# A change to a kernel

A Trainium2 kernel in raw Bass. Each change is traced through the code before it is run; then its result is given, and at the end why.

## The inputs

From the reference program:

~~~python
D_MODEL = 1024
BATCH = 1
SEQ = 128
DEPTH = 2
DEC_BATCH = 1
DEC_SEQ = 256
PAST_LEN = 128
GRID_W = 64
N_EVEN = (DEPTH + 1) // 2
N_ODD = DEPTH // 2
NORM_EPS = 1e-6
ROPE_BASE = 10000.0
HA = 4
DKA = 128
DVA = 128
GLA_CHUNK = 16
HB = 4
DKB = 128
DVB = 128
MLSTM_CHUNK = 64
HQ_C = 8
HKV_C = 2
G_C = HQ_C // HKV_C
HD_C = 64
WINDOW = 128
BAND_BLOCK = 128
H_D = 8
D_CQ = 384
D_C = 256
NOPE = 64
ROPE = 32
VD = 64
Q_BLOCK = 128
D_FF = -(-8 * D_MODEL // (3 * 256)) * 256
MIX_EVEN = HA * DVA + HB * DVB
MIX_ODD = HQ_C * HD_C + H_D * VD
EVEN_SPLITS = (HA * DKA, HA * DKA, HA * DKA, HA * DVA, HA * DVA, HB * DKB, HB * DKB, HB * DVB, HB * DVB, 4 * HB)
ODD_SPLITS = (HQ_C * HD_C, HKV_C * HD_C, HKV_C * HD_C, D_CQ, D_C, ROPE)
P_EVEN = sum(EVEN_SPLITS)
P_ODD = sum(ODD_SPLITS)
F32 = jnp.float32
kernel_name = 'hybrid_diffusion_prefix_trunk_step'
~~~

The reference program's inputs, by name, type and shape:

~~~text
x_prompt: float32 [1, 128, 1024]
x_sample: float32 [1, 256, 1024]
state_hgrn: float32 [1, 1, 2, 4, 128, 128]
state_mlstm_c: float32 [1, 1, 2, 4, 128, 128]
state_mlstm_n: float32 [1, 1, 2, 4, 128]
state_mlstm_m: float32 [1, 1, 2, 4]
cache_swa_k: float32 [1, 1, 128, 2, 64]
cache_swa_v: float32 [1, 1, 128, 2, 64]
cache_mla_ckv: float32 [1, 1, 128, 256]
cache_mla_krope: float32 [1, 1, 128, 32]
c: float32 [1, 1024]
c_ctx: float32 [1024]
w_in_even: float32 [1, 1024, 4624]
hgrn_lower_bounds: float32 [2, 2, 512]
hgrn_norm_g: float32 [1, 128]
mlstm_gate_bias: float32 [1, 4, 4]
mlstm_norm_g: float32 [1, 128]
w_out_even: float32 [1, 1024, 1024]
w_in_odd: float32 [1, 1024, 1440]
swa_sink: float32 [1, 8]
mla_q_norm_g: float32 [1, 384]
mla_w_uq: float32 [1, 384, 768]
mla_kv_norm_g: float32 [1, 256]
mla_w_uk: float32 [1, 256, 512]
mla_w_uv: float32 [1, 256, 512]
w_out_odd: float32 [1, 1024, 1024]
ada_w: float32 [2, 1024, 6144]
ada_b: float32 [2, 6144]
norm1_g: float32 [2, 1024]
norm2_g: float32 [2, 1024]
ffn_w1: float32 [2, 1024, 2816]
ffn_w3: float32 [2, 1024, 2816]
ffn_w2: float32 [2, 2816, 1024]
final_norm_g: float32 [1024]
~~~

## The kernel

This version passes the check below. Parts that the changes do not touch are left out, as marked.

~~~python
from contextlib import ExitStack
import numpy as np
import concourse.bass as bass
from concourse import mybir
F32 = mybir.dt.float32
F32R = mybir.dt.float32r
BF16 = mybir.dt.bfloat16
I32 = mybir.dt.int32
ALU = mybir.AluOpType
ACT = mybir.ActivationFunctionType
AX = mybir.AxisListType
P = 128
# ... lines 13 to 15 left out
TL = 256
T = TC + TL
# ... lines 18 to 25 left out
TK = T + P
BIG = 1e30
TURN_LAG, VALUE_LAG = 2, 3
PR = 3
# ... lines 30 to 41 left out
for _name, _k in (("ident", 128), ("ones", 128), ("levels", 8 * 128),
# ... lines 43 to 45 left out
NCONST = _n
# ... lines 47 to 50 left out
NALL = _n
def shape_constants():
    out = np.zeros((P, NALL), np.float32)
# ... lines 54 to 56 left out
    put("ident", np.eye(P, dtype=np.float32))
    put("ones", np.ones((P, P), np.float32))
    pos = np.arange(TL)
    rows, cols = (pos // 64).astype(np.float32), (pos % 64).astype(np.float32)
    for name, d, n in (("swa", 64, 2), ("mla", 32, 4)):
        ax, half = d // 2, d // 4
        inv = (10000.0 ** (-np.arange(0, ax, 2, dtype=np.float32) / ax)).astype(np.float32)
        cos, sin = np.zeros((d, TL), np.float32), np.zeros((d, TL), np.float32)
        turn = np.zeros((d, d), np.float32)
        for a, at in ((0, rows), (1, cols)):
# ... lines 67 to 92 left out
VADA, VADA_UP = ADA_PLACES["ffn0"], 12
VADA_AT_UP = {3 + 3 * n // 2: n for n in range(VADA_UP)}
VADA_AT_DOWN = {n: VADA_UP + n for n in range(VADA - VADA_UP)}
def ada_units(place):
    at = 0
    for name, n in ADA_PLACES.items():
        if name == place:
# ... lines 100 to 105 stand in the diff
    add = lambda name, n, kt, cols, first=0: units.extend((name, first + i, kt, cols) for i in range(n))
    def ada(place, first=0, end=None):
        units.extend((f"ada{n // 24}", n % 24, 2, 1024) for n in ada_units(place)[first:end])
    ada("start", 0, 6)
    add("in0", 1, DT, 256)
    ada("start", 6)
    add("in0", 5, DT, 256, 1)
# ... lines 113 to 151 left out
def build(nc, I, O):
    units = plan_units()
    RAW, SPLIT = 3, 2
    number = {(n, i): u for u, (n, i, _, _) in enumerate(units)}
    native = [n.startswith("ada") for n, _, _, _ in units]
    split_units = [u for u in range(len(units)) if not native[u]]
    split_index = {u: s for s, u in enumerate(split_units)}
    native_index = {u: s for s, u in enumerate(u for u in range(len(units)) if native[u])}
    ctx = ExitStack()
    with ctx:
        def sb(name, shape, dt=F32):
            return ctx.enter_context(nc.sbuf_tensor(name, shape, dt))
        def sem(name):
            return ctx.enter_context(nc.semaphore(name))
        X = sb("X", [P, DT, T])
        h_hi = sb("h_hi", [P, DT, T], F32R)
        h_lo = sb("h_lo", [P, DT, T], F32R)
        raw = [sb(f"raw{i}", [P, 2048]) for i in range(RAW)]
        w_hi = [sb(f"w_hi{i}", [P, 2048], F32R) for i in range(SPLIT)]
        w_lo = [sb(f"w_lo{i}", [P, 2048], F32R) for i in range(SPLIT)]
        const = sb("const", [P, NCONST])
        vec = sb("vec", [P, NROWS])
        ada_b_col = sb("ada_b_col", [P, 96])
        cond = sb("cond", [P, DT, 32])
        ada_row = sb("ada_row", [P, 2, 256])
        mod = sb("mod", [P, 2, 48, 2])
        gain = sb("gain", [P, 4, DT, 2])
        lb = sb("lb", [P, 8])
        oml = sb("oml", [P, 8])
        bound_exp = sb("bound_exp", [P, 3, 8])
        row_in = sb("row_in", [1, 32])
        rowb = sb("rowb", [P, 32])
        m0_col = sb("m0_col", [4, 2])
        sq = sb("sq", [P, 2, T])
# ... lines 186 to 192 stand in the diff
                return [phase.enter_context(nc.sbuf_tensor(n, s, dt)) for n, s, dt in tensors]
        xtok, vec_rows, ada_rows = overlay([
            ("xtok", [P, NCH, D], F32), ("vec_rows", [P, P], F32), ("ada_rows", [96, P], F32)])
        HB = [P, H, T]
        (q, PFSI, kf, kb, SF, PX, Qd, Kd, Am, S0, C0, va, vb, ga, E67, qm, km, tot, cols) = overlay(
            [("q", HB, F32), ("PFSI", [P, 2, H, T], F32)] + [(n, HB, F32) for n in ("kf", "kb", "SF", "PX", "Qd", "Kd")]
            + [("Am", [P, NCH, H, P], F32), ("S0", [P, 2, H, P], F32), ("C0", [P, 2, H, P + 1], F32),
               ("va", [P, NCH, 512], F32), ("vb", [P, NCH, H, P + 1], F32), ("ga", [P, NCH, 512], F32),
               ("E67", [P, 2, 512], F32), ("qm", HB, F32), ("km", HB, F32), ("tot", [P, 2, H], F32),
               ("cols", [P, 40], F32)])
        PF, SI = PFSI[:, 0], PFSI[:, 1]
        (const_odd, qc, kT, vt, cqf, ckvf, cq_hi, cq_lo, ckv_hi, ckv_lo, kr4, qn, qr, kn, vm, krr, rt, pr, pT,
         cin_k, cin_c, cin_r, ident_r, band_r, out_k, out_c, out_r, st) = overlay([
            ("const_odd", [P, NALL - NCONST], F32), ("qc", [P, 4, T], F32), ("kT", [P, TK], F32), ("vt", [P, 4, P], F32), ("cqf", [P, 3, T], F32),
# ... lines 207 to 213 stand in the diff
        _, x_hi, x_lo = overlay([("below", [P, 22848], F32), ("x_hi", [P, 2048], F32R), ("x_lo", [P, 2048], F32R)])
        u_hi, u_lo, sa, uf, vada_raw = overlay([
            ("u_hi", [P, FT, T], F32R), ("u_lo", [P, FT, T], F32R), ("sa", [P, 2, T], F32), ("uf", [P, 2, T], F32),
            ("vada_raw", [P, 2, 2048], F32)])
        y_all = vada_raw[:].rearrange("p a b -> p (a b)")
        y_tok = y_all[:, 0:NCH * D].rearrange("p (c e) -> p c e", c=NCH)
        y_g = y_all[:, NCH * D:NCH * D + D]
        y_rstd = sq[:, 0, 0:NCH]
        def cst(name):
            a, k = CONSTS[name]
            return const[:, a:a + k] if a < NCONST else const_odd[:, a - NCONST:a - NCONST + k]
        ident, ones = cst("ident"), cst("ones")
# ... lines 226 to 256 left out
        two_banks = [ctx.enter_context(nc.psum_tensor(f"banks{i}", [P, 1024], F32)) for i in range(4)]
        bank = [two_banks[i // 2][:, i % 2 * 512:i % 2 * 512 + 512] for i in range(8)]
        class Ring:
# ... lines 260 to 263 left out
            def fill(self, pe, key):
                m = self.at[key] = len(self.at)
                if m >= self.n:
                    pe.wait_ge(self.free[m % self.n], m // self.n)
                return self.places[self.banks[m % self.n]]
# ... lines 269 to 279 left out
        score = Ring("score", [0, 1], two_banks)
# ... lines 281 to 283 left out
        S = {}
# ... lines 285 to 299 left out
        signal("roped", "cq_sq", "cq_rstd", "cq_t", "cqhi", "cq_ready", "ckv_ready", "cache_ready", "odd_sent",
               "neg_max", "p_ready", "pv_hi", "masks_ready")
# ... lines 302 to 304 left out
        pieces = {u: (2 if n.startswith("up") else 6 if n == "uq" else 3 if n == "out1" else 4 if n == "in1" and i < 2 else 1)
                  for u, (n, i, _, _) in enumerate(units)}
# ... lines 307 to 315 left out
        def mix_part(h, tile):
            kind, part, j = tile
            base = 0 if kind == "swa" else 4
# ... lines 319 to 324 left out
            mm.then_inc(S["half_used"], 1)
        jobs = []
        for kind in ("swa", "mla"):
            jobs += [(kind, "ctx", (2 * g, 2 * g + 1), 0, 0, P) for g in range(2)]
            jobs += [(kind, "lat", (j,), t, P, T) for j in range(4) for t in (1, 2)]
        job_tile = [(kind, part, pairs[0] // 2 if part == "ctx" else pairs[0]) for kind, part, pairs, _, _, _ in jobs]
        ends = [(n == 0 or job_tile[n - 1] != job_tile[n], n == len(jobs) - 1 or job_tile[n + 1] != job_tile[n])
# ... lines 332 to 339 stand in the diff
        ring_place = {s: n % SPLIT for n, s in enumerate(ring_units)}
        former = {s: ring_units[n - SPLIT] for n, s in enumerate(ring_units) if n >= SPLIT}
        def high(s):
            return w_hi[ring_place[s]] if s in ring_place else x_hi
        def low_part(s):
            return w_lo[ring_place[s]] if s in ring_place else x_lo
        lo_need = [0]
# ... lines 347 to 349 left out
        def _(pe):
# ... lines 351 to 353 left out
            def three(out, terms, first=True, last=True):
                for j, (s_hi, s_lo, m_hi, m_lo) in enumerate(terms):
# ... lines 356 to 367 left out
            def features(key, u, c, k_tiles=DT, x=(h_hi, h_lo), n=T):
                out = dense.fill(pe, key)[:, 0:n]
# ... lines 370 to 374 left out
            def first_features(keys, u, ready, first=0, end=DT):
                if first == 0:
                    first_outs[:] = [dense.fill(pe, key)[:, 0:T] for key in keys]
                for k in range(first, end):
                    unit_ready(u, k)
                    pe.wait_ge(S["h_ready"], ready + k + 1)
                    for i, out in enumerate(first_outs):
# ... lines 382 to 386 left out
            def tokens(key, u, c, n, chunk, k_tiles=DT, x=(h_hi, h_lo), out=None, more=False, last=True):
                bk = dense.fill(pe, key) if out is None else out[0]
# ... lines 389 to 394 left out
                for j, (s_hi, s_lo, m_hi, m_lo) in enumerate(terms):
# ... lines 396 to 404 left out
            def half_rows(j):
                u, i = number[("in0", j)], j % 2
                for c in range(NCH):
                    if i == 0:
                        halves_out[c] = dense.fill(pe, ("in0v", j // 2, c))
# ... lines 410 to 423 left out
            def turn(ring, key, parts):
                bk = ring.fill(pe, key)
                for at, src in parts:
                    rows, cols = src.shape
                    tr = pe.transpose(bk[0:cols, at:at + rows], src, const[0:rows, 0:rows])
                tr.then_inc(ring.done, 1)
            def strips(out, i, w):
                for k in range(2):
                    for g in range(4):
                        mm = pe.matmul(out[32 * g:32 * g + 32, 0:256], cond[:, 2 * i + k, :], w[:, k, 256 * g:256 * g + 256],
                                       start=i == 0 and k == 0, stop=i == 3 and k == 1, skip_group_check=True)
# ... lines 435 to 449 left out
            def columns_to(end):
                while columns_made[0] < end:
# ... lines 452 to 454 left out
                    for j in range(2):
                        tr = pe.transpose(out[:, j * P:j * P + P], ada_row[:, p % 2, j * P:j * P + P], ident)
                    tr.then_inc(adas.done, 1)
# ... lines 458 to 548 left out
            def level(i):
                pe.wait_ge(S["level_ready"], i + 1)
                for c in range(NCH):
                    out = misc.fill(pe, ("level", i, c))
                    k_side, q_side = (km, q) if i == 0 else (Kd, Qd)
                    for h in range(H):
                        mm = pe.matmul(out[:, h * P:(h + 1) * P], k_side[:, h, c * P:(c + 1) * P],
                                       q_side[:, h, c * P:(c + 1) * P], start=h == 0, stop=h == H - 1,
                                       skip_group_check=True)
                    mm.then_inc(misc.done, 1)
            def gate_step(j):
# ... lines 560 to 570 left out
                elif j == 9:
# ... lines 572 to 574 left out
                    for d, tri, order in ((0, tri_f, (0, 1, 2)), (1, tri_b, (0, 2, 1))):
                        for i, c in enumerate(order):
                            o = out[:, (c * 2 + d) * 4:(c * 2 + d) * 4 + 4]
                            if i == 2:
                                pe.matmul(o, ones, LF[:, order[1], d, :], start=False, stop=False,
                                          skip_group_check=True)
                            mm = pe.matmul(o, tri, LF[:, c, d, :], start=d == 0 and c == 0, stop=True,
                                           skip_group_check=True)
# ... lines 583 to 591 left out
            def hgrn_end(j):
# ... lines 593 to 596 left out
                elif j == 15:
                    for i, c in enumerate((0, 0, 1, 2)):
                        misc.was_read(pe, ("kfin", i))
                        out = misc.fill(pe, ("kv", i))
                        for h in range(H):
                            mm = pe.matmul(out[:, h * P:(h + 1) * P], kt4[i][:, h * P:(h + 1) * P],
                                           va[:, c, h * P:(h + 1) * P], start=h == 0, stop=h == H - 1,
                                           skip_group_check=True)
# ... lines 605 to 696 left out
            out = mix.fill(pe, "n_out")
            mix.was_read(pe, ("X", 2 * H))
            pe.transpose(out[0:8, 0:P], C_new[:, :, P], ident).then_inc(mix.done, 1)
# ... lines 700 to 710 left out
            first_features([("qc", 0), ("qc", 1)], in1(0), 24)
            for j in range(2, 4):
                features(("qc", j), in1(1), j % 2 * P)
# ... lines 714 to 719 left out
            def rotate(key, matrix, src):
                out = misc.fill(pe, key)
                pe.matmul(out[:, 0:TL], matrix, src, start=True, stop=True).then_inc(misc.done, 1)
# ... lines 723 to 727 left out
            def norm_of(key, k_tiles, n0):
                out = misc.fill(pe, key)
# ... lines 730 to 737 left out
            for j in range(4):
                dense.was_read(pe, ("qc", j))
                rotate(("rot", j), turn_s, qc[:, j, P:T])
            dense.was_read(pe, ("kc",))
            rotate(("rot", 4), turn_s, kT[:, P:T])
            dense.was_read(pe, ("kr",))
            out = misc.fill(pe, ("rep",))
            pe.matmul(out[:, 0:T], cst("rep")[96:128, :], krr[96:128, :], start=True, stop=True).then_inc(misc.done, 1)
            misc.was_read(pe, ("rep",))
            rotate(("rot", 5), turn_m, kr4[:, P:T])
            pe.wait_ge(S["cache_in"], 16 * 7)
            turn(misc, ("cache",), [(0, cin_k[:]), (P, cin_r[:].rearrange("p a b -> p (a b)")),
                                    (2 * P, cin_c[:, 0:P]), (3 * P, cin_c[:, P:2 * P])])
            modulation("cq")
            pe.wait_ge(S["cq_ready"], 3)
            for i in range(2):
                u = number[("uq", i)]
                for j in range(2):
                    features(("qn", 2 * i + j), u, j * P, 3, (cq_hi, cq_lo))
                features(("qr", i), u, 2 * P, 3, (cq_hi, cq_lo))
            for i in range(2):
                dense.was_read(pe, ("qr", i))
                rotate(("rot", 6 + i), turn_m, qr[:, i, P:T])
            pe.wait_ge(S["ckv_ready"], 2)
            misc.was_read(pe, ("cache",))
            for j in range(4):
                features(("kn", j), number[("uk", j // 2)], j % 2 * P, 2, (ckv_hi, ckv_lo), n=TK)
            for c in range(4):
                for i in range(2):
                    if i == 0:
                        bk = tokens(("vm", c), number[("uv", 0)], 0, 256, c, 2, (ckv_hi, ckv_lo), last=False)
                    else:
                        tokens(("vm", c), number[("uv", 1)], 0, 256, c, 2, (ckv_hi, ckv_lo), out=(bk, 256))
            release[number[("uv", 0)]] = release[number[("uv", 1)]]
            pe.wait_ge(S["cq_t"], 5)
            turn(misc, ("ctx_cache",), [(0, kT[:, 0:P]), (P, ckvf[:, 0, 0:P]), (2 * P, ckvf[:, 1, 0:P]),
                                        (3 * P, kr4[0:32, 0:P])])
            def scores(n, job):
                kind, part, pairs, t, k0, nk = job
                if n == 0:
                    pe.wait_ge(S["roped"], 8)
                    adas.was_read(pe, ("ada", 11))
                    dense.was_read(pe, ("vm", 3))
# ... lines 781 to 794 stand in the diff
                            mm = pe.matmul(both[:, at:at + P], ident_r[:, :], band_r[:, t - 1, :],
                                           start=False, stop=True, skip_group_check=True)
                else:
                    for i, j in enumerate(pairs):
                        for x in range(2):
                            pe.matmul(both[:, 512 * x + i * nk:512 * x + i * nk + nk],
                                      qn[64 * x:64 * x + 64, j, tq], kn[64 * x:64 * x + 64, j, k0:k0 + nk],
                                      start=i == 0, stop=False, skip_group_check=True)
                    for i, j in enumerate(pairs):
# ... lines 804 to 807 left out
                        for x in range(2):
                            h = 2 * j + x
                            r = h % 4 * 32
                            mm = pe.matmul(both[:, 512 * x + i * nk:512 * x + i * nk + nk],
                                           qr[r:r + 32, h // 4, tq], kr4[r:r + 32, k0:k0 + nk],
                                           start=False, stop=True, skip_group_check=True, tile_position=(r, 0))
                mm.then_inc(score.done, 1)
            def turned(n, job):
# ... lines 816 to 826 stand in the diff
                turned_in.was_read(pe, ("pT", n))
                first, last = ends[n]
                if first:
                    pv_bank[0] = pvs.fill(pe, ("pv", job_tile[n]))
                for i, j in enumerate(pairs):
                    at = i * P if part == "ctx" else (t - 1) * P
                    for k in range(nk // P):
                        chunk = k0 // P + k
                        for x in range(2):
                            v = (vt[:, chunk, 64 * x:64 * x + 64] if kind == "swa"
                                 else vm[:, chunk, (2 * j + x) * 64:(2 * j + x) * 64 + 64])
                            mm = pe.matmul(pv_bank[0][64 * x:64 * x + 64, at:at + P], v,
                                           pT[:, n % 2, 384 * x + i * nk + k * P:384 * x + i * nk + (k + 1) * P],
                                           start=k == 0 and at == 0, stop=k == nk // P - 1, skip_group_check=True)
# ... lines 841 to 846 left out
            for n in range(len(jobs) + VALUE_LAG):
                if n < len(jobs):
                    scores(n, jobs[n])
                if 0 <= n - TURN_LAG < len(jobs):
                    turned(n - TURN_LAG, jobs[n - TURN_LAG])
                if n >= VALUE_LAG:
                    values(n - VALUE_LAG, jobs[n - VALUE_LAG])
# ... lines 854 to 860 left out
            out = misc.fill(pe, "y_stat")
            pe.wait_ge(S["sq_ready"], 10)
            for c in range(NCH):
                for i in range(2):
                    mm = pe.matmul(out[:, c:c + 1], sq[:, i, c * P:(c + 1) * P], ones[:, 0:1],
                                   start=c == 0 and i == 0, stop=i == 1, skip_group_check=True)
            mm.then_inc(misc.done, 1)
        @block.sync
        def _(sp):
# ... lines 870 to 875 left out
            for u, (name, i, kt, cols) in enumerate(units):
# ... lines 877 to 898 left out
                elif name == "in1" and i < 2:
                    src = k_first(w["in1"])[:, :, 0:512].rearrange("p k (g j e) -> p k g j e", g=2, j=4)
                    to = dst.rearrange("p k (j g e) -> p k g j e", j=2, g=2)
                    pieces_of = [(to[:, :, g, j], src[:, :, g, 2 * i + j]) for g in range(2) for j in range(2)]
                elif name == "out1":
                    cols = slice(i * 256, i * 256 + 256)
                    swa = w["out1"][0:512, cols].rearrange("(x j e) n -> e x j n", x=2, j=4)
                    pieces_of = [(dst[64 * x:64 * x + 64, 0:4, :], swa[:, x]) for x in range(2)]
# ... lines 907 to 919 left out
                for to, src in pieces_of:
                    if name == "uq" or (name == "in1" and i < 2):
                        with nc.allow_non_contiguous_dma(reason="short runs of heads"):
                            sp.dma_start(to, src).then_inc(raw_in[u % RAW], 16)
                    else:
                        sp.dma_start(to, src).then_inc(raw_in[u % RAW], 16)
        @block.gpsimd
        def _(pool):
# ... lines 928 to 936 left out
            for s, u in enumerate(split_units):
# ... lines 938 to 941 left out
                for at in range(0, n, 512):
                    to = min(at + 512, n)
                    ins = pool.tensor_tensor(low_part(s)[:, at:to], raw[u % RAW][:, at:to],
# ... lines 945 to 947 left out
        def _(act):
            own = [0]
            split_at = [0]
            def step(ins):
                own[0] += 1
                ins.then_inc(S["act_own"], 1)
                act.wait_ge(S["act_own"], own[0])
# ... lines 955 to 975 left out
            def norm(n, base):
# ... lines 977 to 980 left out
                act.activation(rstd[:, 0, :], rstd[:, 0, :], ACT.Exp, scale=-0.5).then_inc(S["rstd_ready"], 1)
# ... lines 982 to 1058 left out
            act.activation(bound_exp[:, 0:2, :], bound_exp[:, 0:2, :], ACT.Exp).then_inc(S["bounds_exp"], 1)
            act.dma_start(const[:, 2 * P:NCONST], I["shape_constants"][:, 2 * P:NCONST]).then_inc(S["rest_in"], 16)
# ... lines 1061 to 1134 left out
            def values_in(j):
                act.wait_ge(S["weights_exp"], j + 1)
                at = 2 * P - 1 if j % 2 == 0 else 0
                act.activation(k_in[:, j % 2, :], k_tok[:, j // 2 * P:(j // 2 + 1) * P], ACT.Copy,
                               scale=weight_in[j][:, at:at + 1]).then_inc(S["k_in_ready"], 1)
# ... lines 1140 to 1143 left out
            def states(j):
                bk = mix.filled(act, ("X", j))
                if j < 2 * H:
# ... lines 1147 to 1149 left out
                    for c in (1, 2):
                        e = act.activation(state_part[:, j % 2, c, :], bk[:, (c - 1) * (P + 1):c * (P + 1)], ACT.Copy,
                                           scale=ss[:, c, d, h:h + 1])
# ... lines 1153 to 1158 left out
            def roots(ap, ready, done, n):
                act.wait_ge(S[ready], n)
                step(act.activation(ap, ap, ACT.Ln, bias=eps_col[:, :], scale=1.0 / P))
                act.activation(ap, ap, ACT.Exp, scale=-0.5).then_inc(S[done], 1)
            def head_high(i):
                bk = mix.filled(act, ("head", i))
                g = vec[:, ROWS["hgrn_norm_g" if i < H else "mlstm_norm_g"][0]:][:, 0:1]
                act.activation(h_hi[:, i, :], bk[:, 0:T], ACT.Copy, scale=g).then_inc(S["hhi_ready"], 1)
            act.wait_ge(S["m_cols"], 2)
            act.activation(em, em, ACT.Exp, scale=-1.0)
            act.activation(ss, ss, ACT.Exp).then_inc(S["m_cols_exp"], 1)
# ... lines 1170 to 1208 left out
            cache = [(cin_k[:], I["cache_swa_k"].rearrange("b n t h e -> (b n t) (h e)")),
                     (vt[:, 3, :], I["cache_swa_v"].rearrange("b n t h e -> (b n t) (h e)")),
                     (cin_c[:], I["cache_mla_ckv"].rearrange("b n t e -> (b n t) e"))]
            cache += [(cin_r[:, i, :], I["cache_mla_krope"].rearrange("b n t e -> (b n t) e")) for i in range(4)]
            adas.filled(act, ("ada", first_vada + VADA // 4 - 1))
            act.dma_start(const_odd[:, :], I["shape_constants"][:, NCONST:NALL]).then_inc(S["odd_in"], 16)
# ... lines 1215 to 1217 left out
            act.activation(ident_r[:, :], ident, ACT.Copy)
            act.wait_ge(S["odd_in"], 16)
            for t in range(2):
                m = act.activation(band_r[:, t, :], cst(f"band{t}"), ACT.Copy)
            m.then_inc(S["masks_ready"], 1)
            end = end_of("uv", 2)
            for j in range(4):
                ahead("in1", j // 2, end)
                evacuate(dense, ("qc", j), qc[:, j, :], lambda b: b[:, 0:T])
            ahead("in1", 2, end)
            evacuate(dense, ("kc",), kT[:, 0:T], lambda b: b[:, 0:T])
            evacuate(dense, ("vc",), vt[:, 0:3, :], lambda b: b[:, 0:T].rearrange("p (c e) -> p c e", c=3))
            for j in range(3):
                ahead("in1", 3 + j // 2, end)
                evacuate(dense, ("cq", j), cqf[:, j, :], lambda b: b[:, 0:T])
            evacuate(dense, ("ckv", 0), ckvf[:, 0, :], lambda b: b[:, 0:T])
            ahead("in1", 5, end)
            evacuate(dense, ("ckv", 1), ckvf[:, 1, :], lambda b: b[:, 0:T])
            evacuate(dense, ("kr",), krr[96:128, :], lambda b: b[96:128, 0:T])
            low_rank = (("cq_norm", cqf, 3), ("ckv_norm", ckvf, 2))
            for i, (key, src, k_tiles) in enumerate(low_rank):
# ... lines 1239 to 1245 left out
            for i, (key, src, k_tiles) in enumerate(low_rank):
                bk = misc.filled(act, key)
                act.activation(rstd[:, i, :], bk[:, 0:T], ACT.Ln, bias=eps_col[:, :], scale=1.0 / (k_tiles * P))\
                    .then_inc(misc.read(key), 1)
            for i, (key, src, k_tiles) in enumerate(low_rank):
                misc.was_read(act, key)
                act.activation(rstd[:, i, :], rstd[:, i, :], ACT.Exp, scale=-0.5).then_inc(S["cq_rstd"], 1)
            evacuate(misc, ("rep",), kr4[:, 0:T], lambda b: b[:, 0:T])
            for k in range(5):
                act.wait_ge(S["cq_t"], k + 1)
                dst, src = (cq_hi[:, k, :], cqf[:, k, :]) if k < 3 else (ckv_hi[:, k - 3, 0:T], ckvf[:, k - 3, :])
                act.activation(dst, src, ACT.Copy).then_inc(S["cqhi"], 1)
            bk = misc.filled(act, ("cache",))
            act.activation(kT[:, T:TK], bk[:, 0:P], ACT.Copy)
            act.activation(kr4[:, T:TK], bk[:, P:2 * P], ACT.Copy)
            act.activation(ckv_hi[:, :, T:TK], bk[:, 2 * P:512].rearrange("p (k t) -> p k t", k=2), ACT.Copy)\
                .then_inc(S["cache_ready"], 1)
            for i in range(2):
                ahead("uq", i, end)
                for j in range(2):
                    evacuate(dense, ("qn", 2 * i + j), qn[:, 2 * i + j, :], lambda b: b[:, 0:T])
                evacuate(dense, ("qr", i), qr[:, i, :], lambda b: b[:, 0:T])
            for j in range(4):
                ahead("uk", j // 2, end)
                evacuate(dense, ("kn", j), kn[:, j, :], lambda b: b[:, :])
            split_to(end)
            for c in range(4):
                evacuate(dense, ("vm", c), vm[:, c, :], lambda b: b[:, :])
            bk = misc.filled(act, ("ctx_cache",))
            act.activation(out_k[:], bk[:, 0:P], ACT.Copy)
            act.activation(out_c[:], bk[:, P:3 * P], ACT.Copy)
            act.activation(out_r[:], bk[:, 3 * P:3 * P + 32], ACT.Copy).then_inc(misc.read(("ctx_cache",)), 1)
            misc.was_read(act, ("ctx_cache",))
            act.dma_start(O[6].rearrange("b n t h e -> (b n t) (h e)"), out_k[:]).then_inc(S["odd_sent"], 16)
            act.dma_start(O[7].rearrange("b n t h e -> (b n t) (h e)"), vt[:, 0, :]).then_inc(S["odd_sent"], 16)
            act.dma_start(O[8].rearrange("b n t e -> (b n t) e"), out_c[:]).then_inc(S["odd_sent"], 16)
            act.dma_start(O[9].rearrange("b n t e -> (b n t) e"), out_r[:]).then_inc(S["odd_sent"], 16)
            for n in range(len(jobs) + VALUE_LAG):
# ... lines 1284 to 1286 left out
                if 0 <= m < len(jobs):
                    w = len(jobs[m][2]) * jobs[m][5]
                    if m >= 2:
                        if ("pv", m - 2) in marks:
                            act.wait_ge(S["half_used"], marks[("pv", m - 2)])
                        else:
                            pvs.filled(act, ("pv", job_tile[m - 2]))
                    both = turned_in.filled(act, ("pT", m))
                    act.activation(sides(pT[:, m % 2, :], w), sides(both[:, :], w), ACT.Copy)\
                        .then_inc(turned_in.read(("pT", m)), 1)
# ... lines 1297 to 1303 stand in the diff
                    both = score.filled(act, ("s", n))
# ... lines 1305 to 1315 stand in the diff
                    bk = pvs.filled(act, ("pv", job_tile[m]))
                    act.activation(mix_part(h_hi, job_tile[m]), mix_bank(bk, job_tile[m]), ACT.Copy)\
                        .then_inc(S["pv_hi"], 1)
            act.wait_ge(S["odd_sent"], 64)
            out_projection(1, 3)
            norm(3, 32)
            split_to(split_index[number[("up1", 2)]] + 1)
# ... lines 1323 to 1325 left out
            step(act.activation(y_rstd, bk[:, 0:NCH], ACT.Ln, bias=eps_col[:, :], scale=1.0 / D))
            act.activation(y_rstd, y_rstd, ACT.Exp, scale=-0.5).then_inc(S["y_rstd_ready"], 1)
# ... lines 1328 to 1330 left out
            step(act.activation(y_tok[:, 0, :], y_tok[:, 0, :], ACT.Copy, scale=y_rstd[:, 0:1]))
# ... lines 1332 to 1337 left out
        def _(dve):
# ... lines 1339 to 1341 left out
            def step(ins):
                own[0] += 1
                ins.then_inc(S["dve_own"], 1)
                dve.wait_ge(S["dve_own"], own[0])
# ... lines 1346 to 1368 left out
            def gains(n):
                l, k = n // 2, 1 + 3 * (n % 2)
                step(dve.tensor_scalar(gain[:, n], mod[:, l, 8 * k:8 * k + 8, :], 1.0, None, ALU.add))
                g = vec[:, ROWS[f"norm{n % 2 + 1}_g"][0] + 8 * l:][:, 0:8]
                step(dve.tensor_tensor(gain[:, n], gain[:, n], g.unsqueeze(2).to_broadcast([P, 8, 2]), ALU.mult))
            def norm(n, base, place):
                l, k = n // 2, 3 * (n % 2)
                def low(m):
                    dve.wait_ge(S["hhi_ready"], base + m + 1)
                    for c, a, b in ((1, 0, TC), (0, TC, T)):
                        ins = dve.scalar_tensor_tensor(h_lo[:, m, a:b], ht[:, m % 2, a:b], mod[:, l, 8 * k + m, c:c + 1],
# ... lines 1380 to 1382 left out
                for m in range(DT):
                    if m >= 2:
                        dve.wait_ge(S["h_ready"], base + m - 1)
                    for c, a, b in ((1, 0, TC), (0, TC, T)):
                        ins = dve.scalar_tensor_tensor(ht[:, m % 2, a:b], X[:, m, a:b], gain[:, n, m, c:c + 1],
                                                       rstd[:, 0, a:b], ALU.mult, ALU.mult)
# ... lines 1389 to 1394 left out
            def add_squares(n, m):
                if m == 0:
                    step(dve.tensor_tensor(sq[:, 0, :], X[:, 0, :], X[:, 0, :], ALU.mult))
                elif m < DT - 1:
                    step(dve.tensor_tensor(sq[:, 1, :], X[:, m, :], X[:, m, :], ALU.mult))
                    ins = dve.tensor_tensor(sq[:, 0, :], sq[:, 0, :], sq[:, 1, :], ALU.add)
                    if m < DT - 2:
                        step(ins)
# ... lines 1403 to 1405 left out
                else:
                    dve.tensor_tensor(sq[:, 1, :], X[:, m, :], X[:, m, :], ALU.mult).then_inc(S["sq_ready"], 1)
            def take_y(m):
# ... lines 1409 to 1412 left out
                dve.tensor_tensor(y_tok[:, :, f], bk[:, 0:T].rearrange("p (c e) -> p c e", c=NCH),
                                  y_g[:, f].unsqueeze(1).to_broadcast([P, NCH, P]), ALU.mult)\
                    .then_inc(misc.read(("y", m)), 1)
            def residual(key, n, l, m, k):
                bk = dense.filled(dve, key)
                for c, a, b in ((1, 0, TC), (0, TC, T)):
                    ins = dve.scalar_tensor_tensor(X[:, m, a:b], bk[:, a:b], mod[:, l, 8 * k + m, c:c + 1],
                                                   X[:, m, a:b], ALU.mult, ALU.add)
# ... lines 1421 to 1423 left out
            def ffn(l):
# ... lines 1425 to 1428 left out
                for f in range(FT):
# ... lines 1430 to 1433 left out
                    dve.tensor_tensor(uf[:, f % 2, :], sa[:, f % 2, :], bk[:, 0:T], ALU.mult)\
# ... lines 1435 to 1462 left out
                    dve.tensor_copy(X[:, 4 * g:4 * g + 4, c * P:(c + 1) * P],
                                    bk[:, :].rearrange("p (j t) -> p j t", j=4)).then_inc(dense.read(("x", c, g)), 1)
            bk = misc.filled(dve, "vec")
            dve.tensor_copy(vec[:, :], bk[:, 0:NROWS]).then_inc(misc.read("vec"), 1)
            bk = misc.filled(dve, "ada_b")
            dve.tensor_copy(ada_b_col[:, :], bk[:, 0:96]).then_inc(misc.read("ada_b"), 1)
# ... lines 1469 to 1475 stand in the diff
                add_squares(0, m)
            modulation("start", 4)
            biases_to(2)
            gains(0)
            norm(0, 0, None)
            b0, b1 = col("hgrn_lower_bounds")[:, 0:8], col("hgrn_lower_bounds")[:, 8:16]
            step(dve.tensor_tensor(bound_exp[:, 2, :], b0, b1, ALU.max))
# ... lines 1483 to 1485 left out
            step(dve.tensor_tensor(bound_exp[:, 2, :], bound_exp[:, 0, :], bound_exp[:, 1, :], ALU.add))
            step(dve.reciprocal(bound_exp[:, 2, :], bound_exp[:, 2, :]))
            step(dve.tensor_tensor(lb[:, :], bound_exp[:, 0, :], bound_exp[:, 2, :], ALU.mult))
            step(dve.tensor_scalar(oml[:, :], lb[:, :], -1.0, 1.0, ALU.mult, ALU.add))
# ... lines 1490 to 1494 left out
            step(dve.memset(PX[:], 1.0))
            def odd(t, h, side):
                return t[:, h, :].rearrange("p (n two) -> p n two", two=2)[:, :, side]
            for d, (f, k) in enumerate(((PF, kf), (SI, kb))):
                for h in range(H):
                    j = 4 * d + h
                    dense.was_read(dve, ("in0", 4 + j))
                    step(dve.tensor_scalar(f[:, h, :], f[:, h, :], oml[:, j:j + 1], lb[:, j:j + 1], ALU.mult, ALU.add))
                    step(dve.tensor_scalar(k[:, h, :], f[:, h, :], -1.0, 1.0, ALU.mult, ALU.add))
                    near, far, product = (1, 0, SF) if d == 0 else (0, 1, PX)
                    if d:
                        ins = dve.tensor_tensor(km[:, h, :], kf[:, h, :], kb[:, h, :], ALU.add)
# ... lines 1507 to 1511 left out
                    ins = dve.tensor_tensor(odd(Qd, h, near), odd(q, h, near), odd(f, h, near), ALU.mult)
# ... lines 1513 to 1515 left out
                    step(dve.tensor_tensor(odd(f, h, near), odd(f, h, near), odd(f, h, far), ALU.mult))
            dve.wait_ge(S["rest_in"], 16)
            lv = cst("levels")
            def gate_step(i):
                G5 = G.rearrange("p c (d k h) -> p c d k h", d=2, k=2)
                if i == 1:
                    bk = dense.filled(dve, "gates")
                    dve.tensor_tensor(G, bk[:, 0:48].rearrange("p (c j) -> p c j", c=NCH),
                                      rowb[:, 8:24].unsqueeze(1).to_broadcast([P, NCH, 16]), ALU.add)\
# ... lines 1525 to 1527 left out
                    step(dve.tensor_scalar(LF, G5[:, :, :, 1, :], 0.0, None, ALU.min))
# ... lines 1529 to 1542 left out
            def running_max():
# ... lines 1544 to 1551 left out
                step(ins)
                step(dve.tensor_tensor(row_B, row_B, row_M, ALU.add))
                for d, t in ((0, P - 1), (1, 0)):
                    dve.tensor_copy(m_out[:, d:d + 1], row_B[:, d, t:t + 1]).then_inc(S["rows_m"], 1)
            for i, L in enumerate(LEVELS):
                if i >= 2:
                    misc.filled(dve, ("level", i - 1, 2))
                    halves = lambda t: flat(t).rearrange("p (n two l) -> p n two l", two=2, l=L)
# ... lines 1560 to 1562 left out
                    mul = lambda o, a, b: dve.tensor_tensor(o, a, b, ALU.mult)
# ... lines 1564 to 1568 left out
                    wide = lambda v: v.to_broadcast([P, n, L])
                    mul(sfv[:, :, A, :], sfv[:, :, A, :], wide(fv[:, :, B, L - 1:L]))
                    step(mul(pxv[:, :, B, :], pxv[:, :, B, :], wide(sv[:, :, A, 0:1])))
                    n = 1536 // (2 * L)
                    wide = lambda v: v.to_broadcast([P, n, L])
                    mul(fv[:, :, B, :], fv[:, :, B, :], wide(fv[:, :, A, L - 1:L]))
                    step(mul(sv[:, :, A, :], sv[:, :, A, :], wide(sv[:, :, B, 0:1])))
                for c in range(NCH):
# ... lines 1577 to 1579 left out
                    if i == 0:
                        dve.tensor_tensor(Am[:, c], b3, mask, ALU.mult).then_inc(misc.read(("level", i, c)), 1)
# ... lines 1582 to 1586 left out
            dve.tensor_tensor(PX[:, :, 0:P], PX[:, :, 0:P], kb[:, :, 0:P], ALU.mult).then_inc(S["kfin_ready"], 1)
# ... lines 1588 to 1591 left out
            for o, f in ((Qd, PF), (Kd, SI)):
                dve.tensor_tensor(o[:, :, P:T], q[:, :, P:T], f[:, :, P:T], ALU.mult).then_inc(S["qi_ready"], 1)
            running_max()
            dve.wait_ge(S["state_in"], 16)
            for d in range(2):
                bk = misc.filled(dve, ("kv", 2 + d))
                for h in range(H):
                    ins = dve.scalar_tensor_tensor(S1[:, d, h, :], S0[:, d, h, :], tot[:, d, h:h + 1], bk[:, h * P:(h + 1) * P],
# ... lines 1600 to 1613 left out
            def weights(j):
# ... lines 1615 to 1619 left out
                ins = dve.tensor_tensor(Aw[:, j % 2, :], weight_in[j], bk[:, d * P:d * P + 512], ALU.mult)
# ... lines 1621 to 1624 left out
            def finish(j):
# ... lines 1626 to 1642 left out
                for c in range(NCH):
                    if d == 0:
                        ins = dve.tensor_scalar(hm[:, c, h, :], n2[:, c, 0:P], dn[:, c:c + 1], None, ALU.mult)
                    else:
                        ins = dve.scalar_tensor_tensor(hm[:, c, h, :], n2[:, c, 0:P], dn[:, c:c + 1], hm[:, c, h, :],
                                                       ALU.mult, ALU.add)
                ins.then_inc(S["h_done"], 1)
                dve.wait_ge(S["h_done"], j + 1)
            def scale_head(i):
                h = i % H
                for c in range(NCH):
                    if i < H:
                        ins = dve.scalar_tensor_tensor(o_hg[:, c, h, :], o_hg[:, c, h, :], rms_hg[:, c, h:h + 1],
                                                       gate_hg[:, c, h, :], ALU.mult, ALU.mult)
                    else:
                        ins = dve.scalar_tensor_tensor(hm[:, c, h, :], hm[:, c, h, :], rms_ml[:, h, c:c + 1],
                                                       gate_ml[:, c, h, :], ALU.mult, ALU.mult)
                ins.then_inc(S["ht_ready"], 1)
            def head_low(i):
# ... lines 1662 to 1664 left out
                dve.scalar_tensor_tensor(h_lo[:, i, :], bk[:, 0:T], g, h_hi[:, i, :].bitcast(F32), ALU.mult, ALU.subtract)\
# ... lines 1666 to 1701 left out
            def rope(i):
                x = (qc[:, i, P:T] if i < 4 else kT[:, P:T] if i == 4 else kr4[:, P:T] if i == 5
                     else qr[:, i - 6, P:T])
                kind = "swa" if i < 5 else "mla"
# ... lines 1706 to 1708 left out
                dve.tensor_tensor(rt[:, 0, :], x, cst(kind + "_cos"), ALU.mult)
                dve.tensor_tensor(rt[:, 1, :], bk[:, 0:TL], cst(kind + "_sin"), ALU.mult)\
                    .then_inc(misc.read(("rot", i)), 1)
                misc.was_read(dve, ("rot", i))
                dve.tensor_tensor(x, rt[:, 0, :], rt[:, 1, :], ALU.add).then_inc(S["roped"], 1)
# ... lines 1714 to 1718 left out
            for k in range(5):
                i = 0 if k < 3 else 1
                dve.wait_ge(S["cq_rstd"], i + 1)
                src = cqf[:, k, :] if i == 0 else ckvf[:, k - 3, :]
                g = col("mla_q_norm_g", k) if i == 0 else col("mla_kv_norm_g", k - 3)
                dve.scalar_tensor_tensor(src, src, g, rstd[:, i, :], ALU.mult, ALU.mult).then_inc(S["cq_t"], 1)
            for k in range(5):
                dve.wait_ge(S["cqhi"], k + 1)
                if k < 3:
                    dve.tensor_tensor(cq_lo[:, k, :], cqf[:, k, :], cq_hi[:, k, :].bitcast(F32), ALU.subtract)\
                        .then_inc(S["cq_ready"], 1)
                else:
                    dve.tensor_tensor(ckv_lo[:, k - 3, 0:T], ckvf[:, k - 3, :], ckv_hi[:, k - 3, 0:T].bitcast(F32),
# ... lines 1732 to 1736 left out
            dve.tensor_tensor(ckv_lo[:, :, T:TK], bk[:, 2 * P:512].rearrange("p (k t) -> p k t", k=2),
                              ckv_hi[:, :, T:TK].bitcast(F32), ALU.subtract).then_inc(misc.read(("cache",)), 1)
            rope(6)
            rope(7)
            for n in range(len(jobs) + VALUE_LAG):
                if n < len(jobs):
                    kind, part, pairs, t, k0, nk = jobs[n]
                    scale = 64 ** -0.5 if kind == "swa" else 96 ** -0.5
                    np_, nh = len(pairs), 2 * len(pairs)
# ... lines 1746 to 1773 stand in the diff
                    tile = job_tile[n - VALUE_LAG]
                    dve.wait_ge(S["pv_hi"], list(dict.fromkeys(job_tile)).index(tile) + 1)
                    bk = pvs.filled(dve, ("pv", tile))
                    dve.tensor_tensor(mix_part(h_lo, tile), mix_bank(bk, tile), mix_part(h_hi, tile).bitcast(F32),
                                      ALU.subtract).then_inc(pvs.read(("pv", tile)), 1)
            for m in range(DT):
# ... lines 1780 to 1788 left out
            for c in range(1, NCH):
                dve.tensor_scalar(y_tok[:, c, :], y_tok[:, c, :], y_rstd[:, c:c + 1], None, ALU.mult)\
# ... lines 1791 to 1796 left out
_OUTS = [(1, TC, D), (1, TL, D), (1, 1, 2, H, P, P), (1, 1, 2, H, P, P), (1, 1, 2, H, P), (1, 1, 2, H),
         (1, 1, TC, 2, 64), (1, 1, TC, 2, 64), (1, 1, TC, 256), (1, 1, TC, 32)]
def kernel(**inputs):
# ... lines 1800 to 1802 left out
    arrays, I, O = {}, {}, []
    for name in _INS + ["shape_constants"]:
        a = np.ascontiguousarray(inputs[name] if name in inputs else shape_constants())
        arrays[f"in_{name}"] = a
        I[name] = nc.dram_tensor(f"in_{name}", a.shape, mybir.dt.from_np(a.dtype), kind="ExternalInput").ap()
    for i, shape in enumerate(_OUTS):
        O.append(nc.dram_tensor(f"out_{i}", shape, F32, kind="ExternalOutput").ap())
# ... lines 1810 to 1812 left out
~~~

## The check

Each version is built for the chip and then run in the instruction-level simulator with its race detector on. The run must end, and the outputs must be finite and agree with the reference within bounds. A version can fail by a data race, a semaphore race, a deadlock, NaN or inf, wrong values, a read of memory that it has not written, or a refusal by the build. The simulator fills memory that was never written with NaN and refuses most reads of bytes that still belong to an earlier tile.

## Change 1, to the kernel above

~~~diff
--- before.py
+++ after.py
@@ -100,6 +100,7 @@
             return range(at, at + n)
         at += n
     raise KeyError(place)
+SIDE = 386
 SEAM_UNITS = (("up0", 0), ("in1", 0), ("up1", 0))
 def plan_units():
     units = []
@@ -186,7 +187,7 @@
         rstd = sb("rstd", [P, 2, T])
         ht = sb("ht", [P, 2, T])
         eps_col = sb("eps_col", [P, 1])
-        neg_sink = sb("neg_sink", [P, 8])
+        sink_score = sb("sink_score", [P, 8])
         gates = sb("gates", [P, 178])
         def overlay(tensors):
             with ExitStack() as phase:
@@ -207,7 +208,7 @@
             ("ckvf", [P, 2, T], F32), ("cq_hi", [P, 3, T], F32R), ("cq_lo", [P, 3, T], F32R),
             ("ckv_hi", [P, 2, TK], F32R), ("ckv_lo", [P, 2, TK], F32R), ("kr4", [P, TK], F32),
             ("qn", [P, 4, T], F32), ("qr", [P, 2, T], F32), ("kn", [P, 4, TK], F32), ("vm", [P, 4, 512], F32),
-            ("krr", [P, T], F32), ("rt", [P, 2, TL], F32), ("pr", [P, PR, 768], F32), ("pT", [P, 2, 768], F32),
+            ("krr", [P, T], F32), ("rt", [P, 2, TL], F32), ("pr", [P, PR, 2 * SIDE], F32), ("pT", [P, 2, 768], F32),
             ("cin_k", [P, P], F32), ("cin_c", [P, 256], F32), ("cin_r", [P, 4, 32], F32),
             ("ident_r", [P, P], BF16), ("band_r", [P, 2, P], BF16),
             ("out_k", [P, P], F32), ("out_c", [P, 256], F32), ("out_r", [P, 32], F32), ("st", [P, PR, 5, 4], F32)])
@@ -332,8 +333,8 @@
                 for n in range(len(jobs))]
         def sides(ap, w):
             return ap.rearrange("p (x n) -> p x n", x=2)[:, :, 0:w]
-        def sinks(ap, pairs):
-            return ap.rearrange("p (x j) -> p x j", x=2)[:, :, pairs[0]:pairs[-1] + 1]
+        def width(job):
+            return job[5] + (job[0] == "swa")
         vada_at_up = {f + 1: n // 4 for f, n in VADA_AT_UP.items() if n % 4 == 3}
         vada_at_down = {min(m + 1, DT - 1): n // 4 for m, n in VADA_AT_DOWN.items() if n % 4 == 3}
         ring_units = [s for s, u in enumerate(split_units) if units[u][:2] not in SEAM_UNITS]
@@ -781,14 +782,19 @@
                     misc.was_read(pe, ("cache",))
                     misc.was_read(pe, ("ctx_cache",))
                     pe.wait_ge(S["masks_ready"], 1)
-                both = score.fill(pe, ("s", n))
+                both, wide = score.fill(pe, ("s", n)), width(job)
                 tq = slice(t * P, (t + 1) * P)
                 if kind == "swa":
                     for i, j in enumerate(pairs):
                         for x in range(2):
-                            mm = pe.matmul(both[:, 512 * x + i * nk:512 * x + i * nk + nk],
-                                           qc[64 * x:64 * x + 64, j, tq], kT[64 * x:64 * x + 64, k0:k0 + nk],
-                                           start=i == 0, stop=t == 0, skip_group_check=True)
+                            pe.matmul(both[:, 512 * x + i * wide:512 * x + i * wide + nk],
+                                      qc[64 * x:64 * x + 64, j, tq], kT[64 * x:64 * x + 64, k0:k0 + nk],
+                                      start=i == 0, stop=t == 0, skip_group_check=True)
+                    for i, j in enumerate(pairs):
+                        for x in range(2):
+                            at = 512 * x + i * wide + nk
+                            mm = pe.matmul(both[:, at:at + 1], ident, sink_score[:, 4 * x + j:4 * x + j + 1],
+                                           start=False, stop=True, skip_group_check=True)
                     if t:
                         for x in range(2):
                             at = 512 * x + (P if t == 1 else 0)
@@ -816,11 +822,12 @@
                 kind, part, pairs, t, k0, nk = job
                 pe.wait_ge(S["p_ready"], n + 1)
                 both = turned_in.fill(pe, ("pT", n))
-                w = len(pairs) * nk
                 for x in range(2):
-                    for i in range(w // P):
-                        at = 384 * x + i * P
-                        tr = pe.transpose(both[:, 512 * x + i * P:512 * x + i * P + P], pr[:, n % PR, at:at + P], ident)
+                    for i in range(len(pairs)):
+                        for k in range(0, nk, P):
+                            at = SIDE * x + i * width(job) + k
+                            to = 512 * x + i * nk + k
+                            tr = pe.transpose(both[:, to:to + P], pr[:, n % PR, at:at + P], ident)
                 tr.then_inc(turned_in.done, 1)
             def values(n, job):
                 kind, part, pairs, t, k0, nk = job
@@ -1297,7 +1304,7 @@
                 if n < len(jobs):
                     kind, part, pairs, t, k0, nk = jobs[n]
                     scale = 64 ** -0.5 if kind == "swa" else 96 ** -0.5
-                    s_, pr_, nh = st[:, n % PR], pr[:, n % PR], 2 * len(pairs)
+                    s_, pr_, wide = st[:, n % PR], pr[:, n % PR], width(jobs[n])
                     act.wait_ge(S["neg_max"], n + 1)
                     if n >= PR:
                         turned_in.filled(act, ("pT", n - PR))
@@ -1305,11 +1312,9 @@
                     for x in range(2):
                         for i in range(len(pairs)):
                             c = x * len(pairs) + i
-                            e = act.activation(pr_[:, 384 * x + i * nk:384 * x + (i + 1) * nk],
-                                               both[:, 512 * x + i * nk:512 * x + (i + 1) * nk], ACT.Exp,
+                            e = act.activation(pr_[:, SIDE * x + i * wide:SIDE * x + (i + 1) * wide],
+                                               both[:, 512 * x + i * wide:512 * x + (i + 1) * wide], ACT.Exp,
                                                scale=scale, bias=s_[:, 1, c:c + 1], accum_out=s_[:, 2, c:c + 1])
-                    if kind == "swa":
-                        e = act.activation(s_[:, 3, 0:nh], s_[:, 3, 0:nh], ACT.Exp)
                     e.then_inc(score.read(("s", n)), 1)
                 m = n - VALUE_LAG
                 if m >= 0 and ends[m][1]:
@@ -1469,7 +1474,7 @@
             bk = misc.filled(dve, "rowb")
             dve.tensor_copy(rowb[:, :], bk[:, 0:32]).then_inc(misc.read("rowb"), 1)
             misc.was_read(dve, "rowb")
-            step(dve.tensor_scalar(neg_sink[:, :], rowb[:, 0:8], -1.0, None, ALU.mult))
+            step(dve.tensor_scalar(sink_score[:, :], rowb[:, 0:8], 64 ** 0.5, None, ALU.mult))
             modulation("start", 2, 4)
             dense.was_read(dve, ("x", NCH - 1, 1))
             for m in range(DT):
@@ -1746,28 +1751,20 @@
                     s_ = st[:, n % PR]
                     two = lambda k: s_[:, k, 0:nh].rearrange("p (x j) -> p x j", x=2)
                     both = score.filled(dve, ("s", n))
-                    step(dve.tensor_reduce(two(0), sides(both[:, :], np_ * nk).rearrange("p x (i k) -> p x i k", i=np_),
+                    step(dve.tensor_reduce(two(0), sides(both[:, :], np_ * width(jobs[n])).rearrange("p x (i k) -> p x i k", i=np_),
                                            AX.X, ALU.max))
-                    if kind == "swa":
-                        step(dve.scalar_tensor_tensor(two(1), two(0), -scale, sinks(neg_sink[:, :], pairs),
-                                                      ALU.mult, ALU.min))
-                        dve.tensor_tensor(two(3), sinks(rowb[:, 0:8], pairs), two(1), ALU.add)\
-                            .then_inc(S["neg_max"], 1)
-                    else:
-                        dve.tensor_scalar(s_[:, 1, 0:nh], s_[:, 0, 0:nh], -scale, None, ALU.mult)\
-                            .then_inc(S["neg_max"], 1)
+                    dve.tensor_scalar(s_[:, 1, 0:nh], s_[:, 0, 0:nh], -scale, None, ALU.mult).then_inc(S["neg_max"], 1)
                 if 1 <= n <= len(jobs):
                     kind, part, pairs, t, k0, nk = jobs[n - 1]
                     np_, nh = len(pairs), 2 * len(pairs)
                     s_ = st[:, (n - 1) % PR]
                     score.was_read(dve, ("s", n - 1))
-                    if kind == "swa":
-                        step(dve.tensor_tensor(s_[:, 2, 0:nh], s_[:, 2, 0:nh], s_[:, 3, 0:nh], ALU.add))
                     step(dve.reciprocal(s_[:, 4, 0:nh], s_[:, 2, 0:nh]))
                     for x in range(2):
                         for i in range(np_):
                             c = x * np_ + i
-                            p = pr[:, (n - 1) % PR, 384 * x + i * nk:384 * x + (i + 1) * nk]
+                            at = SIDE * x + i * width(jobs[n - 1])
+                            p = pr[:, (n - 1) % PR, at:at + nk]
                             ins = dve.tensor_scalar(p, p, s_[:, 4, c:c + 1], None, ALU.mult)
                     ins.then_inc(S["p_ready"], 1)
                 if n >= VALUE_LAG and ends[n - VALUE_LAG][1]:
~~~

### Trace

1. The diff, hunk by hunk.
 - `SIDE = 386` is a new pitch for one side of `pr`.
 - `neg_sink` [P, 8] becomes `sink_score` [P, 8], the same size.
 - `pr` goes from [P, 3, 768] to [P, 3, 772] inside the odd overlay.
 - `sinks` goes. `width(job)` is nk + 1 for swa and nk for mla.
 - `scores` moves the second pair to pitch `wide` and adds one-column matmuls of `ident` by `sink_score`, in the score banks.
 - `turned` reads `pr` at the new pitch.
 - The Exp covers `wide` columns, and the separate sink Exp goes.
 - DVE writes `sink_score` as 8 times the sink.
 - The maximum covers the sink column. The min, the sink difference and the sum add go. Normalisation uses the new pitch.

2. Shapes. TC is 128, TL 256, T 384 and TK 512. A swa ctx job has nk = 128, wide = 129 and two pairs, so 258 columns per side. A swa lat job has nk = 384 and wide = 385, one pair. A mla ctx job uses 256 columns and a mla lat job 384. All fit in a 512-column bank and in SIDE = 386. The `pr` columns reached end at 386 + 385 = 771, below 772.

3. Are the accumulation bits right for the sink column? For ctx, i = 0 has `start=True` on each bank of the pair and clears that bank's bits. Data then goes to 0:128 and 129:257, and the sinks to 128 and 257 with `start=False`. Those two columns have clear bits, so they are overwritten, as the Trainium skill's PSUM page states. For lat, data is 0:384, the sink is column 384, and the band adds at 128:256 (t = 1) or 0:128 (t = 2), where bits are set. The last `mm` is the sink for t = 0 and the band otherwise, so `mm.then_inc(score.done, 1)` sits on the last matmul. This closes.

4. Is the sink value right? `ident`.T times a `sink_score` column gives each partition 8·sink of head 4x + j. The removed `sinks` view picked the same column. Exp applies scale 1/8, so the term is exp(sink − max), and `accum_out` includes it. The reduce over `np_ * width` splits 258 as 2 by 129 and includes the sink in the maximum. The arithmetic closes.

5. Is `sink_score` ordered before PE reads it? DVE writes it in a `step`, which waits on `dve_own`. Later DVE work increments `roped`, and PE waits `pe.wait_ge(S["roped"], 8)` at n = 0. The operand is fp32 in SBUF with one column, and the output address is a multiple of 4. This closes.

6. `turned` for ctx reads `pr` at 0, 129, 386 and 515 and writes PSUM at 0, 128, 512 and 640. For lat it reads 0, 128, 256 and 386, 514, 642. The sink columns are skipped. The copy to `pT` keeps w = 256 or 384 with pitch 384. DVE normalises `at:at + nk`, the same columns. `neg_max` still gets one increment per job and `p_ready` one. The removed `s_[:, 3]` has no remaining printed reader. This closes.

7. What does the growth of `pr` move? Everything after `pr` in the overlay shifts by at least 3·4 = 12 fp32 words, or 48 bytes. Another overlay names a fixed place: `("below", [P, 22848], F32), ("x_hi", [P, 2048], F32R)`. Where does the odd overlay stand against word 22848?
 Words after `const_odd`, before the change: qc 1536, kT 512, vt 512, cqf 1152, ckvf 768, cq_hi and cq_lo 2304, ckv_hi and ckv_lo 2048, kr4 512, qn 1536, qr 768, kn 2048, vm 2048, krr 384, rt 512. The sum is 16640. Then pr 2304 gives 18944, pT 1536 gives 20480, cin_k 128, cin_c 256 and cin_r 128 give 20992, ident_r (bf16) 64 and band_r 128 give 21184.

8. The size of `const_odd` is on lines left out. The names used in this phase are swa and mla cos and sin (4·256 = 1024), two turn matrices, `rep`, and `band0` and `band1` (5·128 = 640 at 128 columns each), which makes 1664. Then `band_r` ends at 21184 + 1664 = 22848, exactly the length of `below`. That equality supports the count: the old layout placed `x_hi` directly behind `band_r`, over `out_k`, `out_c`, `out_r` and `st`, which are needed only later.
 After the change `band_r` ends at word 22860 at the earliest. At least the last 12 words, bf16 columns 104:128 of `band_r[:, 1, :]`, share bytes with the head of `x_hi`. Any padding of 9264 bytes would only add to the shift.

9. Is `x_hi` live when `band_r` is written? `high(s)` returns `x_hi` for a split unit outside the ring, and `SEAM_UNITS` holds `("in1", 0)`. So the high half of the first odd weight unit lies there. PE reads it in `first_features([("qc", 0), ("qc", 1)], in1(0), 24)`, and words 0:12 belong to its first k tile.
 ACT issues `m = act.activation(band_r[:, t, :], cst(f"band{t}"), ACT.Copy)` before its first `evacuate(dense, ("qc", 0), ...)`. The printed wait before it is `odd_in`, which says only that the constants have landed. No printed line makes ACT wait for PE to finish with `x_hi`, and `masks_ready` orders only the later mask read.

10. Could the order of the split save it? If the split of `in1` 0 ran earlier, as a seam unit suggests, ACT overwrites weights while PE may read them: an unordered write and read. If it ran after the masks, it would destroy at least 24 band columns and give wrong masks for t = 2. Lines 1215 to 1217 are left out and might hold a wait, but ordering the write before the reads would still corrupt weights. Only PE having finished with `x_hi` would make it harmless.

11. Other uses: `("up1", 0)` also goes to `x_hi`, over `band_r` bytes that PE needs only for swa lat jobs, before the mla jobs. `st` and `out_*` were already past the boundary and shift by the same amount. The total stays below the even overlay's 26180 words, so space is not refused.

12. Weighing: the sink arithmetic, bits and pitches hold. The shift puts the tail of `band_r` on the head of `x_hi`. The first consequence is ACT's mask write against PE's reads of the `in1` 0 weights, with no order between them in the printed lines. Wrong values are second. The forecast is a data race, with the hidden constant size as the remaining doubt.

Verdict before the run: it fails with a data race (chance of passing: 10 in 100).

### Result

The version failed with a data race.

~~~text
RaceCondition: Single-core race (core 0)
WRITE(band_r) without proper synchronization with prior op READ(x_hi) which is PE instruction #3284, but this WRITE is only synchronized with PE instructions through #3274.
Prior Instruction I-3928 :  PE Matmult out=[dt.float32@banks0_set:[[1024, 128], [1, 384]]] in=[dt.float32r@h_lo_set:[[3072, 128], [1, 384]], dt.float32r@x_hi_set:[[2048, 128], [1, 128]]] start_tensor_calc=False stop_tensor_calc=False tile_size=(128, 128) tile_position=(0, 0) 
Current Instruction I-8667 : ACT Activation out=[dt.bfloat16@band_r_set+128:[[256, 128], [1, 128]]] in=[dt.float32@const_odd_set+1408:[[1664, 128], [1, 128]], 0, 1, 0] func=ActivationFunctionType.Copy  update:S[masks_ready]++1
~~~

## Trying a fix

Step 9 found this. ACT's unordered WRITE is `band_r_set+128`, the t = 1 mask; the READ is PE's #3284 on `x_hi`, while ACT is synchronized only through #3274. The `const_odd` row of 1664 confirms step 8's count. `band_r` must end by word 22848.

~~~diff
--- before.py
+++ after.py
@@ -203,13 +203,13 @@
                ("cols", [P, 40], F32)])
         PF, SI = PFSI[:, 0], PFSI[:, 1]
-        (const_odd, qc, kT, vt, cqf, ckvf, cq_hi, cq_lo, ckv_hi, ckv_lo, kr4, qn, qr, kn, vm, krr, rt, pr, pT,
-         cin_k, cin_c, cin_r, ident_r, band_r, out_k, out_c, out_r, st) = overlay([
+        (const_odd, qc, kT, vt, cqf, ckvf, cq_hi, cq_lo, ckv_hi, ckv_lo, kr4, qn, qr, kn, vm, krr, pr, pT,
+         cin_k, cin_c, cin_r, ident_r, band_r, rt, out_k, out_c, out_r, st) = overlay([
             ("const_odd", [P, NALL - NCONST], F32), ("qc", [P, 4, T], F32), ("kT", [P, TK], F32), ("vt", [P, 4, P], F32), ("cqf", [P, 3, T], F32),
             ("ckvf", [P, 2, T], F32), ("cq_hi", [P, 3, T], F32R), ("cq_lo", [P, 3, T], F32R),
             ("ckv_hi", [P, 2, TK], F32R), ("ckv_lo", [P, 2, TK], F32R), ("kr4", [P, TK], F32),
             ("qn", [P, 4, T], F32), ("qr", [P, 2, T], F32), ("kn", [P, 4, TK], F32), ("vm", [P, 4, 512], F32),
-            ("krr", [P, T], F32), ("rt", [P, 2, TL], F32), ("pr", [P, PR, 2 * SIDE], F32), ("pT", [P, 2, 768], F32),
+            ("krr", [P, T], F32), ("pr", [P, PR, 2 * SIDE], F32), ("pT", [P, 2, 768], F32),
             ("cin_k", [P, P], F32), ("cin_c", [P, 256], F32), ("cin_r", [P, 4, 32], F32),
-            ("ident_r", [P, P], BF16), ("band_r", [P, 2, P], BF16),
+            ("ident_r", [P, P], BF16), ("band_r", [P, 2, P], BF16), ("rt", [P, 2, TL], F32),
             ("out_k", [P, P], F32), ("out_c", [P, 256], F32), ("out_r", [P, 32], F32), ("st", [P, PR, 5, 4], F32)])
         _, x_hi, x_lo = overlay([("below", [P, 22848], F32), ("x_hi", [P, 2048], F32R), ("x_lo", [P, 2048], F32R)])
~~~

With `rt` behind it, `band_r` ends at word 22352. `rt` then ends at 22864 and alone crosses onto `x_hi`; DVE likely writes it only after PE's `rot` matmuls, which follow `first_features`. The total is unchanged. The risk is that `cin_*`, `ident_r` and `band_r` move 500 words down onto `vada_raw[:, 1]`, where the `cin` loads already partly lay behind the last `adas.filled`. That ordering should suffice, so a pass is likely. Chance of passing: 85 in 100.

The patched version passed the check.

The run confirms the new placement of `rt`; it was not run on a chip. The patch takes `band_r` off `x_hi`, adds no wait and keeps the whole change. The last 16 words of `rt` now share bytes with `x_hi`, and the pass in the simulator shows that the existing waits order them. Three points need correcting: "500 words" is 496 against the kernel, and against the failing version it is 512; "must end" is too strong, since ordering the mask write after PE's reads would do; `out_*` and `st` also lie on `x_hi`. The forecast guessed at left-out lines for `rt`.

## Why change 1 failed

The deciding rule is from the code and the message: where two tensors share bytes, a write of one needs an order against the accesses of the other. Before the change no order was needed here, because `band_r` ended exactly where `x_hi` starts and the two shared nothing.

A chip could be harmed too: the overlay is real SBUF, and the Trainium skill's overview calls unsynced concurrent access a real hazard. An early ACT write replaces weights with mask values.

The trace in hindsight. The forecast of a data race was right. Step 7 decided it by asking what the growth of `pr` moves, and steps 8 and 9 carried it through. Step 8 took the size of `const_odd` from names, and the message bears it out. Steps 9 and 10 rested on the left-out lines before the mask copies; the message settles that they hold no sufficient wait. The patched version keeps the sink column, its pitches and `sink_score`, so its pass supports steps 3 to 6 in the simulator.

To carry over. When a tensor inside a hand-packed overlay grows, add up the words up to every fixed boundary such as `below`, and for each later tensor that now crosses into another buffer, check that the code's waits keep either from being written while the other's data is still needed.
